# A change to a kernel

A Trainium2 kernel in raw Bass. Each change is traced through the code before it is run; then its result is given, and at the end why.

## The inputs

From the reference program:

~~~python
D_MODEL = 1024
BATCH = 1
SEQ = 256
DEPTH = 2
GRID_W = 64
CTX_LEN = 256
Q_BLOCK = 128
ROPE_THETA = 10000.0
EPS = 1e-6
MLA_HEADS = 4
MLA_Q_LORA = 256
MLA_KV_LORA = 128
MLA_NOPE = 64
MLA_ROPE = 32
MLA_V = 64
MLA_QK = MLA_NOPE + MLA_ROPE
MLA_IN = MLA_Q_LORA + MLA_KV_LORA + MLA_ROPE
GQA_Q_HEADS = 4
GQA_KV_HEADS = 2
GQA_GROUP = GQA_Q_HEADS // GQA_KV_HEADS
GQA_HEAD_DIM = 64
GQA_IN = (GQA_Q_HEADS + 2 * GQA_KV_HEADS) * GQA_HEAD_DIM
ML_HEADS = 4
ML_HEAD_DIM = 64
ML_WIDTH = ML_HEADS * ML_HEAD_DIM
ML_CHUNK = 64
ML_IN = 4 * ML_WIDTH + 4 * ML_HEADS
HY_WIDTH = 256
HY_ORDER = 2
HY_BANDS = 16
HY_FEAT = 1 + 2 * HY_BANDS
HY_HIDDEN = 64
HY_IN = (HY_ORDER + 1) * HY_WIDTH
HY_DECAY_TARGET = 1e-2
HY_SHORT_PCT = 0.3
HY_LONG_PCT = 1.5
N_BRANCH = 4
BRANCH_W = 256
GATE_IN = N_BRANCH * D_MODEL
IN_OFFSETS = (MLA_IN, MLA_IN + GQA_IN, MLA_IN + GQA_IN + ML_IN, MLA_IN + GQA_IN + ML_IN + HY_IN)
D_IN = MLA_IN + GQA_IN + ML_IN + HY_IN + GATE_IN
PEER_HEADS = 8
~~~

The reference program's inputs, by name, type and shape:

~~~text
x: float32 [1, 256, 1024]
c: float32 [1, 1024]
ctx: float32 [1, 256, 1024]
c_ctx: float32 [1024]
ada_w: float32 [2, 1024, 6144]
ada_b: float32 [2, 6144]
norm1: float32 [2, 1024]
norm2: float32 [2, 1024]
w_in: float32 [2, 1024, 6832]
mla_q_norm: float32 [2, 256]
mla_kv_norm: float32 [2, 128]
mla_w_uq: float32 [2, 256, 384]
mla_w_ukv: float32 [2, 128, 512]
mla_qk_norm_q: float32 [2, 96]
mla_qk_norm_k: float32 [2, 96]
gqa_qk_norm_q: float32 [2, 64]
gqa_qk_norm_k: float32 [2, 64]
ml_gate_b: float32 [2, 4, 4]
ml_norm: float32 [2, 4, 64]
hy_conv: float32 [2, 3, 768]
hy_w1: float32 [2, 33, 64]
hy_b1: float32 [2, 64]
hy_freq: float32 [2, 2, 64]
hy_w2: float32 [2, 64, 64]
hy_b2: float32 [2, 64]
hy_w3: float32 [2, 64, 1024]
hy_bias: float32 [2, 2, 256]
w_branch: float32 [2, 4, 256, 1024]
w_out: float32 [2, 1024, 1024]
peer_wq: float32 [2, 1024, 2048]
peer_subkeys: float32 [2, 8, 2, 128, 128]
peer_u: float32 [2, 16384, 1024]
peer_v: float32 [2, 16384, 1024]
~~~

## The kernel

This version passes the check below. Parts that the changes do not touch are left out, as marked.

~~~python
from contextlib import ExitStack, contextmanager
import concourse.bass as bass
from concourse import mybir
F32 = mybir.dt.float32
F32R = mybir.dt.float32r
U32 = mybir.dt.uint32
ALU = mybir.AluOpType
ACT = mybir.ActivationFunctionType
AX = mybir.AxisListType
P = 128
D = 1024
KD = D // P
# ... lines 13 to 21 left out
MLA_QK = MLA_NOPE + MLA_PE
GQA_Q, GQA_KV, HD = 4, 2, 64
ML_H = 4
ML_W = ML_H * HD
HY_W = 256
# ... lines 27 to 41 left out
def stage(nc, *names):
    NUMBER[0] += 1
    sems = [nc.alloc_semaphore(f"{n}_{NUMBER[0]}") for n in names]
# ... lines 45 to 71 left out
    for v, at in ((V_N1, KD), (V_N2, 4 * KD)):
# ... lines 73 to 96 left out
def begin(nc, m, d):
    rows = [small_vectors(d, l) for l in range(LAYERS)]
    N = len(rows[0])
    with ExitStack() as ctx:
# ... lines 101 to 113 left out
        def _(sp):
            sp.dma_start(crow[0:KD, :], d["c"].rearrange("o (k p) -> (o k) p", p=P)).then_inc(c_in, 16)
            sp.dma_start(crow[KD:, :], d["c_ctx"].rearrange("(k p) -> k p", p=P)).then_inc(c_in, 16)
            sp.dma_start(m.sq[:, :, :], d["k_square"].rearrange("(c p) n -> p c n", p=P)).then_inc(consts_in, 16)
# ... lines 118 to 125 left out
            for at, n, w, src, c0 in rows[0][:N // 2]:
                sp.dma_start(vrow[0][at:at + n, c0:c0 + w], src).then_inc(vecs_in, 16)
            for at, n, w, src, c0 in rows[1][:N // 2]:
                sp.dma_start(vrow[1][at:at + n, c0:c0 + w], src).then_inc(vecs_in, 16)
        @block.tensor
        def _(pe):
            pe.wait_ge(consts_in, 16)
            pe.wait_ge(c_in, 32)
            nc.tensor.transpose(m.ps[:, 7, 0:2 * KD], crow[:, :], m.sq[0:2 * KD, C_ID, 0:2 * KD]).then_inc(c_turned, 1)
# ... lines 135 to 161 left out
            for l in range(LAYERS):
                nc.tensor.transpose(m.ps[:, l, 0:P], vrow[l][:, :], m.sq[:, C_ID, :]).then_inc(vecs_turned, 1)
        @block.scalar
        def _(act):
            act.wait_ge(zeroed, LAYERS)
            for at, n, w, src, c0 in rows[0][N // 2:]:
                act.dma_start(vrow[0][at:at + n, c0:c0 + w], src).then_inc(vecs_in, 16)
            for at, n, w, src, c0 in rows[1][N // 2:]:
                act.dma_start(vrow[1][at:at + n, c0:c0 + w], src).then_inc(vecs_in, 16)
            act.wait_ge(c_copied, 1)
            nc.scalar.activation(cexp[:, :], craw[:, :], ACT.Exp, scale=-1.0).then_inc(c_exp, 1)
            for r in range(2):
                act.wait_ge(m_mult, r + 1)
                nc.scalar.copy(row[:, r, :], m.ps[:, 4 + r, 0:MCH]).then_inc(m_out, 1)
                if r == 0:
                    for k in range(KD):
                        act.wait_ge(tok_turned, k + 1)
                        nc.scalar.copy(m.resid[:, k, :], m.ps[:, k % 4, :]).then_inc(resid_by_act, 1)
            for r in range(2):
# ... lines 181 to 183 left out
                nc.scalar.copy(dst, src).then_inc(m_placed, 1)
        @block.vector
        def _(dve):
# ... lines 187 to 205 left out
T = 256
class Part:
    after = ()
# ... lines 209 to 224 left out
    at = [((j + 0.5) / len(s), n, x) for n, s in enumerate(strings) for j, x in enumerate(s)]
    return [x for _, _, x in sorted(at, key=lambda a: a[:2])]
class Sems:
# ... lines 228 to 230 left out
    def __call__(self, *names):
        NUMBER[0] += 1
        got = [self.nc.alloc_semaphore(f"{n}_{NUMBER[0]}") for n in names]
        self.owned += got
        return got
def perform(nc, sems, plan):
    with nc.Block() as block:
        @block.sync
        def _(sp):
# ... lines 240 to 242 left out
        def _(pool):
# ... lines 244 to 246 left out
        def _(pe):
# ... lines 248 to 250 left out
        def _(act):
# ... lines 252 to 254 left out
        def _(dve):
# ... lines 256 to 259 left out
class Modulation(Part):
    STEPS = 7
    RING = 2
    def __init__(self, nc, sems, m, rounds, raw, row, bank):
        self.nc, self.m, self.rounds, self.raw, self.row, self.bank = nc, m, rounds, raw, row, bank
        self.ticks = self.STEPS * len(rounds)
        self.mult, self.out, self.turned, self.placed, *self.ins = sems(
            "m_mult", "m_out", "m_turned", "m_placed", *[f"m_in{r}" for r in range(self.RING)])
    def load(self, pool, j):
        if j >= self.RING:
            pool.wait_ge(self.mult, j - self.RING + 1)
        weights, lo, _ = self.rounds[j // 4]
# ... lines 272 to 282 left out
    def tensor(self, pe, i):
# ... lines 284 to 296 left out
        if s == 5:
# ... lines 298 to 301 left out
            ins.then_inc(self.turned, 1)
    def scalar(self, act, i):
        nc, m = self.nc, self.m
        r, s = divmod(i, self.STEPS)
        if s == 4:
            act.wait_ge(self.mult, 4 * (r + 1))
            if r >= 1:
                act.wait_ge(self.turned, r)
            nc.scalar.copy(self.row[:, :], m.ps[:, self.bank, 0:MCH]).then_inc(self.out, 1)
        if s == 6:
            _, lo, products = self.rounds[r]
            act.wait_ge(self.turned, r + 1)
            src = m.ps[:, self.bank, 0:MCH].rearrange("p (b q c) -> p q b c", b=MCH // P, q=MQ)[:, :, :, 0:2]
            dst = products[:, lo // P:lo // P + MROUND // P, :].rearrange("p (q b) r -> p q b r", q=MQ)
            nc.scalar.copy(dst, src).then_inc(self.placed, 1)
class Norm(Part):
    ticks = 6
    def __init__(self, nc, sems, m, mod, at, lo, h, rs, bank, after=()):
        self.nc, self.m, self.mod, self.at, self.lo, self.h, self.rs, self.bank = nc, m, mod, at, lo, h, rs, bank
        self.kind, self.after = (1 if lo < CTX else 0), after
        self.own = sems.own
        self.steps, self.lined, self.normed = sems("n_steps", "n_lined", "n_normed")
        self.SUMMED, self.SCALED, self.ROOTED = KD + 1, KD + 2, KD + 3
    def scalar(self, act, i):
# ... lines 326 to 333 left out
        if i == 5:
            for k in range(KD):
                act.wait_ge(self.lined, k + 1)
                nc.scalar.activation(h[:, k, :], h[:, k, :], ACT.Identity,
                                     bias=self.mod[:, self.at + k, self.kind:self.kind + 1]).then_inc(self.normed, 1)
# ... lines 339 to 362 left out
class Projection(Part):
    def __init__(self, nc, sems, m, w_in, bias, f, kv, s, full, ring, gbias, banks, after, room=()):
        self.nc, self.m, self.f, self.ring, self.gbias, self.banks, self.after = nc, m, f, ring, gbias, banks, after
# ... lines 366 to 416 left out
        self.done = [(self.act_out, (self.n + 1) // 2), (self.dve_out, self.n // 2)]
        self.freed = [(self.mult, self.first[-1]), (self.mult, self.n)]
        self.last = (len(self.chunks) - 1) % 2
    def load(self, sp, c):
        if c >= 2:
            sp.wait_ge(self.mult, self.first[c - 1])
        c0, n = self.chunks[c]
        sp.dma_start(self.ring[:, c % 2, :, 0:n], self.w_in[:, :, c0:c0 + n]).then_inc(self.ins[c % 2], 16)
# ... lines 425 to 437 left out
        c, at, n, b, dsts = self.groups[i]
# ... lines 439 to 457 left out
    def out_of(self, i):
        _, _, n, b, dsts = self.groups[i]
        ps, bank = self.m.ps, self.banks[i % 2]
# ... lines 461 to 482 left out
class Heads(Part):
    def __init__(self, nc, sems, m, vec, d, l, f, kv, s, full, x, banks, after):
        self.nc, self.m, self.vec, self.d, self.l, self.f, self.kv = nc, m, vec, d, l, f, kv
        self.s, self.full, self.x, self.banks, self.after = s, full, x, banks, after
# ... lines 487 to 508 left out
        self.done = [(self.x_done, self.n), (self.v_out, 1)]
# ... lines 510 to 519 left out
    def tile(self, buf, j):
        _, rows, a, _, _, _ = self.tiles[j]
# ... lines 522 to 524 left out
    def scalar(self, act, i):
        nc, m, x, kv, f = self.nc, self.m, self.x, self.kv, self.f
        if i == 0:
            self.enter(act)
            for j, (lat, _) in enumerate(self.lats):
                nc.scalar.activation(x.sq[:, j, :], lat, ACT.Square).then_inc(self.lat_steps, 1)
# ... lines 531 to 534 left out
        if i == 4:
            nc.scalar.copy(kv.km[64:96, :, self.cols], f.kpe[64:96, :].unsqueeze(1).to_broadcast([32, MLA_H, T])
                           ).then_inc(self.kpe_out, 1)
        if 6 <= i < 6 + MLA_H:
# ... lines 539 to 541 left out
            if self.full:
                nc.scalar.copy(f.qm[0:MLA_QK, h, :], m.ps[0:MLA_QK, bank, 0:T])
            nc.scalar.copy(kv.km[0:MLA_NOPE, h, self.cols], m.ps[0:MLA_NOPE, bank, T:2 * T]).then_inc(self.up_out, 1)
        for j, s in self.hop(i):
            t, rows, a, _, _, _ = self.tiles[j]
# ... lines 547 to 554 left out
            if s == 2:
# ... lines 556 to 558 left out
                nc.scalar.activation(self.tile(x.rs2, j), m.ps[0:rows, self.banks[0], 0:a * T], ACT.Sqrt,
                                     scale=1.0 / (MLA_QK if rows == MLA_QK else HD), bias=m.eps[0:rows, :]
                                     ).then_inc(self.x_root, 1)
    def tensor(self, pe, i):
        nc, m, x = self.nc, self.m, self.x
        X = self.banks
        if i == 1:
            self.enter(pe)
            pe.wait_ge(self.lat_steps, self.SQUARED)
            if self.full:
                for j in range(2):
                    nc.tensor.matmul(m.ps[:, X[0], 0:T], m.sq[:, C_ONES, :], x.sq[:, j, :], start=(j == 0),
                                     stop=(j == 1))
            nc.tensor.matmul(m.ps[:, X[0], T:2 * T], m.sq[:, C_ONES, :], x.sq[:, len(self.lats) - 1, :], start=True,
                             stop=True).then_inc(self.lat_steps, 1)
        W = MLA_NOPE + MLA_V
        if 5 <= i < 5 + MLA_H:
# ... lines 576 to 581 left out
            if self.full:
                for k in range(2):
                    nc.tensor.matmul(m.ps[0:MLA_QK, X[h % 2], 0:T], x.wuq[:, k, h * MLA_QK:(h + 1) * MLA_QK],
                                     x.lat[:, k, :], start=(k == 0), stop=(k == 1))
            nc.tensor.matmul(m.ps[0:MLA_NOPE, X[h % 2], T:2 * T], x.wukv[:, h * W:h * W + MLA_NOPE],
                             x.lat[:, len(self.lats) - 1, :], start=True, stop=True).then_inc(self.up_mult, 1)
        if i == 9:
            pe.wait_ge(self.up_out, MLA_H - 1)
            vcols = x.wukv.rearrange("p (h c) -> p h c", h=MLA_H)[:, :, MLA_NOPE:]
            for b in range(2):
                ins = nc.tensor.matmul(m.ps[:, X[0], b * T:b * T + T], x.lat[:, len(self.lats) - 1, b * P:(b + 1) * P],
                                       vcols, start=True, stop=True)
            ins.then_inc(self.v_mult, 1)
        for j, s in self.hop(i):
            _, rows, a, _, _, rot = self.tiles[j]
            if s == 1:
# ... lines 598 to 602 left out
                ones = m.sq[0:rows, C_BONES if rows == P else C_ONES, 0:rows]
                nc.tensor.matmul(m.ps[0:rows, X[0], 0:a * T], ones, self.tile(x.sq2, j), start=True, stop=True
                                 ).then_inc(self.x_sum, 1)
            if s == 4 and self.rotary:
# ... lines 607 to 611 left out
                nc.tensor.matmul(m.ps[0:rows, X[1], 0:a * T], m.sq[0:rows, rot, 0:rows], self.tile(x.xn, j), start=True,
                                 stop=True).then_inc(self.x_rot, 1)
    def vector(self, dve, i):
        nc, m, x, vec = self.nc, self.m, self.x, self.vec
# ... lines 616 to 623 left out
        if i == 4:
# ... lines 625 to 627 left out
            for j, (lat, v) in enumerate(self.lats):
                last = j == len(self.lats) - 1
                nc.vector.scalar_tensor_tensor(out=x.lat[:, j, :], in0=lat, scalar=vec[:, v:v + 1],
                                               in1=x.rs[:, T:] if last else x.rs[:, 0:T], op0=ALU.mult, op1=ALU.mult
                                               ).then_inc(self.lat_steps, 1)
        if i == 10:
            dve.wait_ge(self.v_mult, 1)
            nc.vector.tensor_copy(self.kv.vm[:, 2 * self.s:2 * self.s + 2, :].rearrange("p b n -> p (b n)"),
                                  m.ps[:, self.banks[0], :]).then_inc(self.v_out, 1)
        for j, s in self.hop(i):
            t, rows, a, v, table, _ = self.tiles[j]
            if s == 3:
# ... lines 640 to 642 left out
                ins = nc.vector.scalar_tensor_tensor(out=out, in0=t, scalar=vec[0:rows, v:v + 1],
# ... lines 644 to 652 left out
                xc = x.xc[0:rows, 0:a * T].rearrange("p (a t) -> p a t", a=a)
                got = m.ps[0:rows, self.banks[1], 0:a * T].rearrange("p (a t) -> p a t", a=a)
                self.own.step(nc.vector.tensor_tensor(xc, got, table_of(table + 1), ALU.mult))
                self.own.link(nc.vector.tensor_tensor(t, self.heads_of(x.xn, j), table_of(table), ALU.mult))
                nc.vector.tensor_tensor(t, t, xc, ALU.add).then_inc(self.x_done, 1)
                dve.wait_ge(self.x_done, j + 1)
class Attention(Part):
    EVERY = 3
    def __init__(self, nc, sems, m, f, kv, s, x, banks, after):
        self.nc, self.m, self.f, self.x, self.after = nc, m, f, x, after
        self.S, self.TB, self.V = banks
# ... lines 664 to 686 stand in the diff
        nc, m, x, n = self.nc, self.m, self.x, self.keys
# ... lines 688 to 738 stand in the diff
            self.enter(dve)
        for u, s in self.hop(i):
            if s == 1:
                dve.wait_ge(self.scored, u + 1)
                self.own.link(nc.vector.reduce_max(x.st[:, 2, u:u + 1], m.ps[:, self.S, 0:n], axis=AX.X))
                nc.vector.tensor_scalar(x.st[:, 0, u:u + 1], x.st[:, 2, u:u + 1], -self.units[u][0], None, ALU.mult
                                        ).then_inc(self.maxed, 1)
# ... lines 746 to 751 stand in the diff
    A = 8
    def __init__(self, nc, sems, m, vec, f, kv, s, x, banks, after):
        self.nc, self.m, self.vec, self.f, self.kv, self.s, self.x, self.after = nc, m, vec, f, kv, s, x, after
        self.DB, self.S, self.TB, self.V = banks
        self.ps_of = (2 * s, 2 * s + 1)
        self.nblk = 2 * s + 2
        self.combos = [(dr, pi) for dr in range(2) for pi in range(2)]
        self.units = [(dr, h, pi) for dr in range(2) for h in range(ML_H) for pi in range(2)]
        self.n = len(self.units)
        self.E0 = self.A + self.EVERY * (self.n - 1) + 8
        self.ticks = self.E0 + 8
        (self.f_steps, self.row_steps, self.sum_steps, self.chosen, self.o_gate, self.decayed, self.scored, self.maxed,
         self.exped, self.den_exp, self.weighed, self.turned, self.turn_out, self.summed, self.h_done, self.y_steps
         ) = sems("f_steps", "row_steps", "sum_steps", "chosen_rows", "o_gate", "decayed", "scored", "maxed", "exped",
                  "den_exp", "weighed", "turned", "turn_out", "summed", "h_done", "y_steps")
# ... lines 767 to 770 left out
        self.done = [(self.y_steps, self.Y_OUT)]
# ... lines 772 to 775 left out
    def tensor(self, pe, i):
        nc, m, x, kv, f = self.nc, self.m, self.x, self.kv, self.f
        ident, ones = m.sq[:, C_ID, :], m.sq[:, C_ONES, :]
# ... lines 779 to 781 left out
        if i == 5:
            pe.wait_ge(self.f_steps, self.NEG_F)
            L = self.nblk * 2 * ML_H
            for a, left in enumerate((m.sq[:, C_TRI_F, :], m.sq[:, C_TRI_B, :], ones)):
# ... lines 786 to 789 left out
            for c, (dr, pi) in enumerate(self.combos):
# ... lines 791 to 793 left out
                for j, b in enumerate(self.blocks(dr, pi)):
# ... lines 795 to 797 left out
                    if q == p:
                        terms.append((x.nlf[:, b, own], m.sq[:, tri[dr], :]))
                    else:
                        terms.append((x.lf[:, b, own], m.sq[:, strict[dr], :]))
# ... lines 802 to 809 left out
        for u, s in self.hop(i):
            dr, h, pi = self.units[u]
            c, seen = 2 * dr + pi, self.blocks(dr, pi)
            n, half = len(seen) * P, 64 * (h % 2)
            if s == 0:
# ... lines 815 to 817 left out
                else:
                    pe.wait_ge(self.exped, u)
# ... lines 820 to 822 left out
                nc.tensor.matmul(m.ps[:, self.DB, j * P:(j + 1) * P], ident, m.sq[:, neg[dr], :], start=False, stop=True
                                 ).then_inc(self.decayed, 1)
            if s == 2:
# ... lines 826 to 840 left out
                ins.then_inc(self.scored, 1)
            if s == 4:
                pe.wait_ge(self.weighed, u + 1)
                if u >= 1:
                    pe.wait_ge(self.turn_out, u)
                for j in range(len(seen)):
                    ins = nc.tensor.transpose(m.ps[:, self.TB, j * P:(j + 1) * P], x.a[:, j * P:(j + 1) * P], ident)
                ins.then_inc(self.turned, 1)
            if s == 6:
                pe.wait_ge(self.turn_out, u + 1)
                if u >= 1:
                    pe.wait_ge(self.h_done, u)
                for j, b in enumerate(seen):
                    ins = nc.tensor.matmul(m.ps[:, self.V, 0:HD], x.at[:, j * P:(j + 1) * P],
                                           kv.mv[:, b, h * HD:(h + 1) * HD], start=(j == 0), stop=(j == len(seen) - 1))
                ins.then_inc(self.summed, 1)
        if i == self.E0 + 5:
            pe.wait_ge(self.y_steps, self.Y_DONE)
            for g in range(2):
                for b in range(2):
                    ins = nc.tensor.transpose(m.ps[:, self.TB, g * T + b * P:g * T + (b + 1) * P],
                                              x.hh[:, b, g * P:(g + 1) * P], ident)
            ins.then_inc(self.y_steps, 1)
    def scalar(self, act, i):
        nc, m, x = self.nc, self.m, self.x
        if i == 1:
            self.enter(act)
            act.wait_ge(self.f_steps, self.ABS)
            nc.scalar.activation(x.af, x.af, ACT.Exp, scale=-1.0).then_inc(self.f_steps, 1)
# ... lines 870 to 874 left out
        if i == 6:
            act.wait_ge(self.row_steps, self.ROWED)
            for c, (dr, pi) in enumerate(self.combos):
                own, n = slice(32 * c, 32 * c + ML_H), len(self.blocks(dr, pi)) * P
                nc.scalar.copy(x.rows[own, 0:n], m.ps[own, self.DB, 0:n]).then_inc(self.row_steps, 1)
        for u, s in self.hop(i):
            n = len(self.blocks(*self.units[u][0::2])) * P
            if s == 2:
                act.wait_ge(self.maxed, u + 1)
                if u >= 1:
                    act.wait_ge(self.weighed, u)
                nc.scalar.activation(x.w[:, 0:n], m.ps[:, self.DB, 0:n], ACT.Exp, bias=x.st[:, 1, u:u + 1]
                                     ).then_inc(self.exped, 1)
                nc.scalar.activation(x.st[:, 2, u:u + 1], x.st[:, 0, u:u + 1], ACT.Exp, scale=-1.0
                                     ).then_inc(self.den_exp, 1)
            if s == 5:
                act.wait_ge(self.turned, u + 1)
                if u >= 1:
                    act.wait_ge(self.summed, u)
                nc.scalar.copy(x.at[:, 0:n], m.ps[:, self.TB, 0:n]).then_inc(self.turn_out, 1)
# ... lines 895 to 897 left out
    def vector(self, dve, i):
        nc, m, x, kv, own = self.nc, self.m, self.x, self.kv, self.own
        if i == 0:
# ... lines 901 to 905 left out
            for c in range(len(self.combos)):
                ins = nc.vector.tensor_copy(
                    x.pick[32 * c:32 * c + ML_H, :, :],
                    m.sq[32 * c:32 * c + ML_H, C_ID, 32 * c:32 * c + ML_H].unsqueeze(2).to_broadcast([ML_H, ML_H, P]))
# ... lines 910 to 932 left out
        for u, s in self.hop(i):
# ... lines 934 to 937 left out
            if s == 1:
# ... lines 939 to 942 left out
                nc.vector.tensor_tensor(x.st[:, 1, u:u + 1], prefix, x.st[:, 0, u:u + 1], ALU.subtract
                                        ).then_inc(self.maxed, 1)
            if s == 3:
                dve.wait_ge(self.exped, u + 1)
                dve.wait_ge(self.scored, u + 1)
                if u >= 1:
                    dve.wait_ge(self.turned, u)
                nc.vector.tensor_tensor_reduce(x.a[:, 0:n], x.w[:, 0:n], m.ps[:, self.S, 0:n], HD ** -0.5, 0.0, ALU.mult,
                                               ALU.add, x.st[:, 4, u:u + 1]).then_inc(self.weighed, 1)
# ... lines 952 to 958 left out
            if s == 7:
                own.meet()
                dve.wait_ge(self.summed, u + 1)
# ... lines 962 to 970 left out
        if i == self.E0:
# ... lines 972 to 974 left out
            nc.vector.tensor_scalar(x.nr, x.nr, 1.0 / HD, EPS, ALU.mult, ALU.add).then_inc(self.y_steps, 1)
# ... lines 976 to 982 left out
        if i == self.E0 + 7:
            dve.wait_ge(self.y_steps, self.Y_TURNED)
            for g in range(2):
                nc.vector.tensor_scalar(self.f.yT[:, 2, g, :], m.ps[:, self.TB, g * T:(g + 1) * T],
                                        self.vec[:, V_MLN + g:V_MLN + g + 1], None, ALU.mult).then_inc(self.y_steps, 1)
SEQ = 256
KF = SEQ // P
# ... lines 990 to 993 left out
class Filters(Part):
    ticks = 21
    def __init__(self, nc, sems, m, vec, d, l, x, spectra, banks, after=()):
        self.nc, self.m, self.vec, self.d, self.l, self.x, self.after = nc, m, vec, d, l, x, after
        self.spectra, self.banks = spectra, banks
# ... lines 999 to 1002 left out
    def sync(self, sp, i):
# ... lines 1004 to 1012 left out
        if i == 20:
            sp.wait_ge(self.s_out, 4)
            sp.dma_start(self.spectra, x.spec.rearrange("p r k c -> p (r k c)")).then_inc(self.stored, 16)
# ... lines 1016 to 1056 left out
    def scalar(self, act, i):
# ... lines 1058 to 1067 left out
        if 18 <= i < 20:
            r = i - 18
            for kt in range(KF):
                act.wait_ge(self.s_mult, 2 * r + kt + 1)
                nc.scalar.copy(x.spec[:, r, kt, :], m.ps[:, self.banks[kt], :]).then_inc(self.s_out, 1)
    def vector(self, dve, i):
        nc, m, x, own, vec = self.nc, self.m, self.x, self.own, self.vec
# ... lines 1075 to 1117 left out
class Hyena(Part):
    ticks = 18
    def __init__(self, nc, sems, m, vec, d, f, x, spectra, banks, after):
        self.nc, self.m, self.vec, self.d, self.f, self.x, self.after = nc, m, vec, d, f, x, after
        self.spectra, self.banks = spectra, banks
        (self.k_in, self.conv_done, self.z_turned, self.z_out, self.z_mult, self.zf_out, self.yf_done, self.y_mult,
         self.y_out) = sems("k_in", "conv_done", "z_turned", "z_out", "z_mult", "zf_out", "yf_done", "y_mult", "y_out")
        self.own = sems.own
        self.done = [(self.y_out, 4)]
    def sync(self, sp, i):
        x = self.x
        if i == 0:
            self.enter(sp)
            sp.dma_start(x.dft, self.d["k_dft"].rearrange("c (a p) n -> p c a n", p=P)).then_inc(self.k_in, 16)
            sp.dma_start(x.spec.rearrange("p r k c -> p (r k c)"), self.spectra).then_inc(self.k_in, 16)
    def hop(self, i):
        return [(o, i - 4 - 7 * o) for o in range(2) if 0 <= i - 4 - 7 * o < 7]
    def tensor(self, pe, i):
# ... lines 1136 to 1138 left out
        for o, s in self.hop(i):
            if s == 0:
                pe.wait_ge(self.conv_done, 1)
                src = x.cv if o == 0 else x.zt
                if o == 1:
                    pe.wait_ge(self.y_out, 2)
# ... lines 1145 to 1171 left out
    def scalar(self, act, i):
        nc, m, x = self.nc, self.m, self.x
        for o, s in self.hop(i):
            if s == 1:
# ... lines 1176 to 1178 left out
                nc.scalar.copy(x.z.rearrange("p a c -> p (a c)"), m.ps[:, self.banks[0], :]).then_inc(self.z_out, 1)
            if s == 3:
                for r in range(2):
# ... lines 1182 to 1184 left out
                    nc.scalar.copy(x.zf[:, r, :], m.ps[:, self.banks[1 + r], :]).then_inc(self.zf_out, 1)
    def vector(self, dve, i):
# ... lines 1187 to 1205 left out
        for o, s in self.hop(i):
# ... lines 1207 to 1222 left out
            if s == 6:
                dve.wait_ge(self.y_mult, o + 1)
                src = x.cv if o == 0 else x.zt
                for c in range(2):
# ... lines 1227 to 1231 left out
                    nc.vector.tensor_tensor(out, x.zt[:, c, :], x.cv[:, 2 + 2 * o + c, :], ALU.mult
                                            ).then_inc(self.y_out, 1)
STEPS = [(i, k) for i in range(N_BRANCH) for k in range(KD)]
class Gates(Part):
    LOT = 4
    ticks = len(STEPS) + 2
    def __init__(self, nc, sems, m, w_in, f, ring, sig, banks, after, branches, room=None, flip=0):
        self.room_for, self.flip = room if room else [after, after], flip
        self.nc, self.m, self.f, self.ring, self.sig, self.banks, self.after = nc, m, f, ring, sig, banks, after
# ... lines 1241 to 1249 left out
        at = O_GATE + 256 * c
# ... lines 1251 to 1271 left out
    def scalar(self, act, i):
        nc, j, L = self.nc, i - 1, self.LOT
        if 0 <= j < len(STEPS):
# ... lines 1275 to 1279 left out
            nc.scalar.copy(self.sig[:, j % self.room, :], self.m.ps[:, self.banks[j % 2], 0:T]).then_inc(self.out, 1)
# ... lines 1281 to 1285 left out
class Branches(Part):
    ticks = len(STEPS) + 1
    def __init__(self, nc, sems, m, w_branch, f, wb, acc, pr, banks, after, ready):
        self.nc, self.m, self.w, self.f, self.wb, self.acc, self.pr, self.banks = nc, m, w_branch, f, wb, acc, pr, banks
        self.after, self.ready = after, ready
# ... lines 1291 to 1295 left out
        i, half = divmod(c, 2)
# ... lines 1297 to 1323 left out
    def vector(self, dve, t):
# ... lines 1325 to 1341 left out
        nc.vector.tensor_tensor(self.pr[:, n % 2, :], sig, got, ALU.mult).then_inc(self.prod_done, 1)
# ... lines 1343 to 1348 left out
        self.nc, self.m, self.mod, self.acc, self.ring, self.lo, self.banks, self.after = (
            nc, m, mod, acc, ring, lo, banks, after)
# ... lines 1351 to 1353 left out
        self.done = [(self.out, KD)]
# ... lines 1355 to 1392 left out
class Peer(Part):
# ... lines 1394 to 1396 left out
        self.after = after
        self.QB, self.TB = banks
# ... lines 1399 to 1416 left out
        self.normed = []
# ... lines 1418 to 1498 left out
    def ask_scores(self, pe, n):
# ... lines 1500 to 1509 left out
        for part in range(2):
            for c in range(2):
# ... lines 1512 to 1515 left out
                if part == 0 and c == 0:
                    pe.wait_ge(self.wq_in[0], 16 * (s + 1))
                    if self.head(w) == 0:
                        pe.wait_ge(self.normed[p].normed, KD)
# ... lines 1520 to 1542 left out
        for half, at in ((0, -2), (1, 0)):
            t, r = divmod(n - at, 128)
            if r == 0 and 0 <= t < self.n // 128:
                self.free_turns(pe)
                pe.wait_ge(self.normed[t // 2].normed, KD)
# ... lines 1548 to 1552 left out
        for half, at in ((0, 155), (1, 157)):
# ... lines 1554 to 1580 left out
    def copy_scores(self, act, n):
        nc, m, x = self.nc, self.m, self.x
        w = self.window(n, -26)
        if w is not None:
# ... lines 1585 to 1587 left out
            nc.scalar.copy(x.skT.rearrange("p c n -> p (c n)"), m.ps[:, self.TB, 0:2 * P]).then_inc(self.sk_out, 1)
        w = self.window(n, -22)
        if w is not None:
            if self.tile(w) % 2 == 0:
# ... lines 1592 to 1596 left out
                nc.scalar.copy(x.q1[:, self.head(w), :, :], got[:, :, 1, :]).then_inc(self.q_out, 1)
        w = self.window(n, -20)
        if w is not None:
# ... lines 1600 to 1602 left out
            nc.scalar.copy(x.sc.rearrange("p c j -> p (c j)"), m.ps[:, self.QB, 0:2 * P]).then_inc(self.s_out, 1)
# ... lines 1604 to 1608 left out
        if r == 0 and 0 <= t < self.n // 128:
            for half in range(2):
# ... lines 1611 to 1613 left out
                nc.scalar.copy(x.ht[:, half * BANK:(half + 1) * BANK], m.ps[:, self.TB, :]).then_inc(self.h_out, 1)
# ... lines 1615 to 1646 left out
    def dot(self, dve, n):
# ... lines 1648 to 1658 left out
        for half, at in ((0, 156), (1, 158)):
            t, r = divmod(n - at, 128)
            if r == 0 and 0 <= t < self.n // 128:
                dve.wait_ge(self.o_turned, 2 * t + half + 1)
                lo, kind = self.passes[t // 2] + (t % 2) * P, self.kind[t // 2]
                for k in range(4):
                    kk = 4 * half + k
                    ins = nc.vector.scalar_tensor_tensor(
                        out=m.resid[:, kk, lo:lo + P], in0=m.ps[:, self.TB, k * P:(k + 1) * P],
# ... lines 1668 to 1670 left out
    def next_choice(self, dve, n):
# ... lines 1672 to 1675 left out
        if self.choosing is not None and next(self.choosing, "done") == "done":
            self.choosing = None
        w = self.window(n, -5)
        if w is not None:
            dve.wait_ge(self.g_exp, w + 1)
            self.own.link(nc.vector.tensor_reduce(x.dn, x.ex, axis=AX.X, op=ALU.add))
# ... lines 1682 to 1713 left out
    def choose(self, dve, w):
# ... lines 1715 to 1761 left out
        for c in range(2):
            own.step(nc.vector.tensor_tensor(
                x.eq[:, c, :, :], x.partf[:, c, :].unsqueeze(2).to_broadcast([P, TOPK, TOPK]),
                m.sq[:, C_IOTA:C_IOTA + 1, 0:TOPK].to_broadcast([P, TOPK, TOPK]), ALU.is_equal))
# ... lines 1766 to 1771 left out
        own.link(nc.vector.tensor_reduce(x.key, x.eq, axis=AX.X, op=ALU.add))
# ... lines 1773 to 1794 left out
class Finished(Part):
    ticks = 1
    def __init__(self, nc, sems, vec, mod, products, lo, hi, placed, n):
        self.nc, self.own, self.vec, self.mod, self.products = nc, sems.own, vec, mod, products
        self.lo, self.hi, self.placed, self.n = lo, hi, placed, n
        self.finished, = sems("finished")
        self.done = [(self.finished, 1)]
    def vector(self, dve, i):
        dve.wait_ge(self.placed, self.n)
        finish_modulation(self.nc, self.vec, self.own, self.mod, self.products, self.lo, self.hi)
        dve.sem_inc(self.finished, 1)
def cut(arena, at, *shape):
    n = 1
    for a in shape:
        n *= a
    flat = arena[:, at:at + n]
    if len(shape) == 1:
        return flat
    if len(shape) == 2:
        return flat.rearrange("p (a b) -> p a b", a=shape[0])
    if len(shape) == 3:
        return flat.rearrange("p (a b c) -> p a b c", a=shape[0], b=shape[1])
    return flat.rearrange("p (a b c e) -> p a b c e", a=shape[0], b=shape[1], c=shape[2])
FRONT = 9216
def front_memory(arena):
    f = Mem()
    f.h, f.yT = cut(arena, 0, KD, T), cut(arena, 2048, N_BRANCH, 2, T)
    f.cq, f.ckv, f.kpe, f.gq = cut(arena, 4096, 2, T), cut(arena, 4608, T), cut(arena, 4864, T), cut(arena, 5120, 2, T)
    f.mq, f.mo, f.hy = cut(arena, 5632, 2, T), cut(arena, 6144, 2, ML_W), cut(arena, 6656, 6, T)
    f.qm = cut(arena, 8192, MLA_H, T)
    return f
def heads_memory(arena, at):
    x = Mem()
    x.sq, x.rs, x.lat = cut(arena, at, 3, T), cut(arena, at + 768, 2 * T), cut(arena, at + 1280, 3, T)
    x.sq2, x.rs2, x.xn = cut(arena, at + 2048, 2, 512), cut(arena, at + 3072, 2, 512), cut(arena, at + 4096, 2, 512)
    x.xc, x.wuq = cut(arena, at + 5120, 512), cut(arena, at + 5632, 2, MLA_H * MLA_QK)
    x.wukv, x.rope = cut(arena, at + 6400, MLA_H * (MLA_NOPE + MLA_V)), cut(arena, at + 6912, 4, T)
    return x
# ... lines 1833 to 1838 stand in the diff
    x.pick, x.rows, x.og = cut(arena, at, ML_H, P), cut(arena, at + 512, 512), cut(arena, at + 1024, 2, ML_W)
    x.w, x.a, x.at = cut(arena, at + 1536, 512), cut(arena, at + 2048, 512), cut(arena, at + 2560, 512)
    x.hh, x.h2 = cut(arena, at + 3072, 2, ML_W), cut(arena, at + 3584, 2, ML_W)
    x.lf, x.nlf, x.af = (cut(arena, at + 4096 + 32 * j, nblk, 2 * ML_H) for j in range(3))
    x.sums, x.ft = cut(arena, at + 4192, 3, nblk, 2 * ML_H), cut(arena, at + 4288, 2, 2, ML_H)
    x.st, x.nr = cut(arena, at + 4304, 6, 16), cut(arena, at + 4400, 2, ML_H)
    return x
def filter_memory(arena, at):
    x = Mem()
    x.feat, x.w1, x.w2 = cut(arena, at, SEQ)[0:33], cut(arena, at + 256, 64)[0:33], cut(arena, at + 320, 64)[0:64]
    x.w3, x.dec = cut(arena, at + 384, 4 * HY_W)[0:64], cut(arena, at + 1408, KF, HY_W)
    x.dft = cut(arena, at + 1920, 2, KF, SEQ)
# ... lines 1851 to 1855 left out
def hyena_memory(arena, dft, at):
    x = Mem()
    x.dft, x.spec, x.cv = cut(arena, dft, 4, KF, SEQ), cut(arena, at, 2, KF, 2 * HY_W), cut(arena, at + 2048, 6, T)
    x.z, x.zf, x.yf = cut(arena, at + 3584, KF, HY_W), cut(arena, at + 4096, 2, 512), cut(arena, at + 5120, 2, 512)
    x.tmp, x.zt = cut(arena, at + 6144, 512), cut(arena, at + 6656, 2, T)
    return x
def alone(nc, m, d, l, s, kv, spectra, rounds):
    RING, MODR, SIG, X = FRONT, FRONT + 4352, FRONT + 8704, FRONT + 16896
    with sbuf(nc, "arena", [P, X + 12416], F32) as arena, sbuf(nc, "gbias", [1, T + 16], F32) as gbias:
        sems = Sems(nc)
        f, lo = front_memory(arena), s * T
        vec, mod = m.vec[l], m.mod[l]
        ring = cut(arena, RING, 2, KD, 272)
        norm = Norm(nc, sems, m, mod, 0, lo, f.h, cut(arena, SIG, T), 4)
        proj = Projection(nc, sems, m, d["w_in"][l], d["ml_gate_b"][l:l + 1].rearrange("o a h -> o (a h)"), f, kv, s, True,
                          ring, gbias[:, :], (0, 1), [(norm.normed, KD)])
        ready, side = [(norm.normed, KD)], []
        if rounds:
            side = Modulation(nc, sems, m, rounds, cut(arena, MODR, 2, 2, MROUND), cut(arena, MODR + 4096, MCH), 7)
            rest0 = Finished(nc, sems, m.vec[0], m.mod[0], m.products[0], 2 * KD, 6 * KD, side.placed, 4)
            rest1 = Finished(nc, sems, m.vec[1], m.mod[1], m.products[1], 0, 6 * KD, side.placed, 10)
            filt = Filters(nc, sems, m, vec, d, l, filter_memory(arena, X), spectra, (2, 3))
# ... lines 1878 to 1884 stand in the diff
                          cut(arena, X + 8704, 2, T), (6, 7), attn.done + conv.done,
                          [attn.done, attn.done, lstm.done, conv.done])
        gates = Gates(nc, sems, m, d["w_in"][l], f, ring, cut(arena, SIG, 32, T), (0, 1), proj.done, branch,
                      [[proj.freed[0]], [proj.freed[1]]], 1 - proj.last)
        branch.gates = gates
        merged = Merged(nc, sems, m, mod, d["w_out"][l], branch.acc, ring, lo, (2, 3),
                        [(branch.acc_done, len(STEPS)), (gates.mult, len(STEPS))] + lstm.done,
                        [(gates.mult, len(STEPS))])
        g, b = whole(gates), whole(branch)
        plan = []
        if rounds:
# ... lines 1896 to 1901 left out
        plan += braid(whole(attn), whole(conv), g[14:22])
# ... lines 1903 to 1905 left out
def weighed(string, at, end, cost):
    total = sum(cost(x) for x in string)
    places, done = [], 0.0
    for x in string:
        places.append((at + (end - at) * done / total, x))
        done += cost(x)
    return places
def among(main, *placed):
    at = [(n, 0, 0, x) for n, x in enumerate(main)]
    for s in placed:
        at += [(n, 1, j, x) for j, (n, x) in enumerate(s)]
    return [x for *_, x in sorted(at, key=lambda a: a[:3])]
COST = {Norm: 2.0, Projection: 3.5, Heads: 1.8, Attention: 1.1, Mlstm: 1.1, Hyena: 3.3, Gates: 3.3, Branches: 1.0,
# ... lines 1919 to 1921 left out
def experts_beside(nc, m, d, l, kv, spectra):
    Z = FRONT
    with ExitStack() as ctx:
        sb = lambda name, shape, dt=F32: ctx.enter_context(sbuf(nc, name, shape, dt))[tuple(slice(None) for _ in shape)]
        arena, gbias = sb("arena", [P, Z + 8192]), sb("gbias", [1, T + 16])
        h2, x = sb("h2", [P, KD, T]), peer_memory(sb, 2)
        sems = Sems(nc)
        f = front_memory(arena)
        vec, mod = m.vec[l], m.mod[l]
# ... lines 1931 to 1935 left out
        proj = Projection(nc, sems, m, d["w_in"][l], bias(l), f, kv, 1, True, ring, gbias[:, :], (4, 5),
                          [(norm.normed, KD)])
        heads = Heads(nc, sems, m, vec, d, l, f, kv, 1, True, heads_memory(arena, Z), (6, 7),
                      proj.done + [(norm2c.normed, KD)])
        attn = Attention(nc, sems, m, f, kv, 1, attention_memory(arena, Z), (4, 5, 6), heads.done)
        lstm = Mlstm(nc, sems, m, vec, f, kv, 1, mlstm_memory(arena, Z, NB), (4, 5, 6, 7), attn.done)
        conv = Hyena(nc, sems, m, vec, d, f, hyena_memory(arena, 4096, Z), spectra, (4, 5, 6), lstm.done)
        branch = Branches(nc, sems, m, d["w_branch"][l], f, cut(arena, 6144, 2, 2, 512), cut(arena, 4096, KD, T),
                          cut(arena, Z + 7168, 2, T), (6, 7), conv.done, [[], [], [], []])
        gates = Gates(nc, sems, m, d["w_in"][l], f, cut(arena, Z, 2, KD, 256), cut(arena, Z + 4096, 12, T), (4, 5),
                      conv.done, branch)
# ... lines 1947 to 1950 left out
        norm2l = Norm(nc, sems, m, mod, 3 * KD, CTX, h2, cut(arena, 2048, T), 6,
                      merged.done + [(peer.q_mult, 16), (peer.h_turned, 4)])
        peer.normed = [norm2c, norm2l]
        g, b = whole(gates), whole(branch)
        string = whole(norm) + whole(proj) + whole(heads) + whole(attn) + whole(lstm) + whole(conv)
        string += g[:8] + braid(g[8:], b[:len(g) - 8]) + b[len(g) - 8:] + whole(merged) + whole(norm2l)
        first = weighed(string, 2 * (HEAD - 20), 2 * (HEAD + 222), cost)
        products = (Projection, Hyena, Gates, Branches, Merged)
        beside = lambda n: type(max((a for a in first if a[0] <= n), key=lambda a: a[0], default=first[0])[1][0])
        peer.share([v for v in range(256) if v % 3 == 2 and beside(2 * (HEAD + v + peer.LV)) in products])
        vec, mod = m.vec[l + 1], m.mod[l + 1]
        norm_n = Norm(nc, sems, m, mod, 0, 0, f.h, cut(arena, 2560, T), 6, [(norm2l.normed, KD), (peer.o_added, 4)])
        proj_n = Projection(nc, sems, m, d["w_in"][l + 1], bias(l + 1), f, kv, 0, False, ring, gbias[:, :], (4, 5),
                            [(norm_n.normed, KD)], [(norm_n.normed, KD)])
        heads_n = Heads(nc, sems, m, vec, d, l + 1, f, kv, 0, False, heads_memory(arena, Z), (6, 7), proj_n.done)
        filt = Filters(nc, sems, m, vec, d, l + 1, filter_memory(arena, 2048), spectra, (4, 5), heads_n.done)
# ... lines 1967 to 1969 left out
def experts(nc, m, d, l):
    with ExitStack() as ctx:
        sb = lambda name, shape, dt=F32: ctx.enter_context(sbuf(nc, name, shape, dt))[tuple(slice(None) for _ in shape)]
        h2, rs, x = sb("h2", [P, KD, T]), sb("rs", [P, T]), peer_memory(sb, 1)
        sems = Sems(nc)
        norm = Norm(nc, sems, m, m.mod[l], 3 * KD, CTX, h2, rs[:, :], 7)
        peer = Peer(nc, sems, m, m.mod[l], d, l, [CTX], h2, x, (2, 3), [])
        peer.normed = [norm]
        perform(nc, sems, among(whole(peer), [(0, t) for t in whole(norm)]))
def build(nc, d, out):
    NUMBER[:] = [0, 0]
    m = Mem()
    kv = Mem()
    with ExitStack() as ctx:
        sb = lambda name, shape: ctx.enter_context(sbuf(nc, name, shape, F32))
        m.ps = ctx.enter_context(nc.psum_tensor("ps", [P, BANKS, BANK], F32))
        m.sq = sb("squares", [P, C_N, P])
        m.resid = sb("resid", [P, KD, TOK])
        m.cond = sb("cond", [P, KD, 32])
        m.vec = [sb("vec", [P, V_ROWS]) for _ in range(LAYERS)]
        m.mod = [sb("mod", [P, 6 * KD, 2]) for _ in range(LAYERS)]
        m.products = [sb("mod_products", [P, 6 * KD, 2]) for _ in range(LAYERS)]
        m.eps = sb("eps", [P, 1])
        kv.km, kv.vm = sb("km", [P, MLA_H, TOK]), sb("vm", [P, NB, MLA_H * MLA_V])
        kv.gk, kv.gv = sb("gk", [P, TOK]), sb("gv", [P, NB, P])
        kv.mk, kv.mv, kv.mg = sb("mk", [P, 2, TOK]), sb("mv", [P, NB, ML_W]), sb("mg", [P, NB, 4 * ML_H])
        spectra = nc.dram_tensor("spectra", (P, 4 * KF * HY_W), F32, kind="Internal").ap()
# ... lines 1997 to 1999 left out
        alone(nc, m, d, 0, 0, kv, spectra, rounds)
        experts_beside(nc, m, d, 0, kv, spectra)
        alone(nc, m, d, 1, 1, kv, spectra, [])
        experts(nc, m, d, 1)
        store(nc, m, out)
def store(nc, m, out):
    with ExitStack() as ctx:
        tok = ctx.enter_context(sbuf(nc, "tok", [P, 2, D], F32))
        block, turned, copied, stored = ctx.enter_context(stage(nc, "turned", "copied", "stored"))
        @block.tensor
        def _(pe):
            for b in range(2):
                for k in range(KD):
                    ins = nc.tensor.transpose(m.ps[:, 2 * b + k // 4, (k % 4) * P:(k % 4 + 1) * P],
                                              m.resid[:, k, CTX + b * P:CTX + (b + 1) * P], m.sq[:, C_ID, :])
                    if k % 4 == 3:
                        ins.then_inc(turned, 1)
        @block.scalar
        def _(act):
            for i in range(4):
                act.wait_ge(turned, i + 1)
                nc.scalar.copy(tok[:, i // 2, (i % 2) * 512:(i % 2) * 512 + 512], m.ps[:, i, :]).then_inc(copied, 1)
        @block.sync
        def _(sp):
# ... lines 2024 to 2030 left out
def _constants():
# ... lines 2032 to 2036 left out
    for name, base, half, n in (("m", MLA_NOPE, 8, 2), ("g", 0, 16, 4)):
# ... lines 2038 to 2044 left out
    square = np.concatenate([
        r == c, np.ones((P, P)), r // HD == c // HD, r <= c, r >= c, r > c, r < c,
# ... lines 2047 to 2051 left out
    for i, (base, half, reps) in enumerate(((MLA_NOPE, 8, 1), (0, 16, 2))):
# ... lines 2053 to 2084 left out
~~~

## The check

Each version is built for the chip and then run in the instruction-level simulator with its race detector on. The run must end, and the outputs must be finite and agree with the reference within bounds. A version can fail by a data race, a semaphore race, a deadlock, NaN or inf, wrong values, a read of memory that it has not written, or a refusal by the build. The simulator fills memory that was never written with NaN and refuses most reads of bytes that still belong to an earlier tile. The race detector takes semaphore waits and drains, with what follows from them, as order. Queue order serves between TensorE's matmuls and transposes, except in the row-tile case below; on another engine it does not order a compute instruction's write after an earlier compute instruction's read, whatever the distance. It also counts as data races, when nothing orders them, two engines on one PSUM bank and 32-partition quadrant, reads included; two matmuls from different row tiles of one tiling mode into one bank and quadrant; and two Pool instructions in which different Q7 cores both read or both write the same 16 partitions, the cores being counted from each operand's start partition. A wait on an engine's compute instruction covers its earlier compute instructions. Most reads of SBUF or PSUM bytes last written under another tensor's name are refused, padding included.

## Change 1, to the kernel above

~~~diff
--- before.py
+++ after.py
@@ -664,23 +664,23 @@
         self.keys = (s + 1) * T
         self.units = []
         for h in range(4):
-            half = 64 * (h % 2)
             for b in range(2):
                 q = slice(b * P, (b + 1) * P)
                 self.units.append((MLA_QK ** -0.5, f.qm[0:MLA_QK, h, q], kv.km[0:MLA_QK, h, 0:self.keys],
-                                   kv.vm, h * HD, f.yT[half:half + 64, 0, h // 2, q], half))
+                                   kv.vm, h * HD, x.y[:, b, h * HD:(h + 1) * HD]))
         for h in range(4):
-            half, g = 64 * (h % 2), h // 2
+            g = h // 2
             for b in range(2):
                 q = slice(b * P, (b + 1) * P)
                 self.units.append((HD ** -0.5, f.gq[64 * g:64 * g + 64, h % 2, q], kv.gk[64 * g:64 * g + 64, 0:self.keys],
-                                   kv.gv, g * HD, f.yT[half:half + 64, 1, h // 2, q], half))
+                                   kv.gv, g * HD, x.y[:, b, h * HD:(h + 1) * HD]))
         self.n = len(self.units)
         self.ticks = self.EVERY * (self.n - 1) + 9
-        (self.scored, self.maxed, self.exped, self.inverted, self.normed, self.turned, self.turn_out, self.summed, self.y_out
-         ) = sems("scored", "maxed", "exped", "inverted", "normed", "turned", "turn_out", "summed", "y_out")
+        (self.scored, self.maxed, self.exped, self.inverted, self.turned, self.turn_out, self.summed, self.rowed,
+         self.y_turned, self.y_out) = sems("scored", "maxed", "exped", "inverted", "turned", "turn_out", "summed", "rowed",
+                                           "y_turned", "y_out")
         self.own = sems.own
-        self.done = [(self.y_out, self.n)]
+        self.done = [(self.y_out, 2)]
     def hop(self, i):
         return [(u, i - self.EVERY * u) for u in range(self.n) if 0 <= i - self.EVERY * u <= 8]
     def tensor(self, pe, i):
@@ -688,51 +688,57 @@
         if i == 0:
             self.enter(pe)
         for u, s in self.hop(i):
-            _, q, k, v, c0, _, half = self.units[u]
+            _, q, k, v, c0, _ = self.units[u]
             if s == 0:
                 if u >= 1:
                     pe.wait_ge(self.exped, u)
                 nc.tensor.matmul(m.ps[:, self.S, 0:n], q, k, start=True, stop=True).then_inc(self.scored, 1)
-            if s == 5:
-                pe.wait_ge(self.normed, u + 1)
+            if s == 3:
+                pe.wait_ge(self.exped, u + 1)
                 if u >= 1:
                     pe.wait_ge(self.turn_out, u)
+                if u >= 10:
+                    pe.wait_ge(self.y_out, 1)
                 for j in range(n // P):
                     ins = nc.tensor.transpose(m.ps[:, self.TB, j * P:(j + 1) * P], x.pr[:, u % 2, j * P:(j + 1) * P],
                                               m.sq[:, C_ID, :])
                 ins.then_inc(self.turned, 1)
-            if s == 7:
+            if s == 5:
                 pe.wait_ge(self.turn_out, u + 1)
                 if u >= 1:
-                    pe.wait_ge(self.y_out, u)
+                    pe.wait_ge(self.rowed, u)
                 for j in range(n // P):
-                    ins = nc.tensor.matmul(m.ps[half:half + 64, self.V, 0:P], v[:, j, c0:c0 + HD],
-                                           x.pt[:, u % 2, j * P:(j + 1) * P], start=(j == 0), stop=(j == n // P - 1))
+                    ins = nc.tensor.matmul(m.ps[:, self.V, 0:HD], x.pt[:, u % 2, j * P:(j + 1) * P], v[:, j, c0:c0 + HD],
+                                           start=(j == 0), stop=(j == n // P - 1))
                 ins.then_inc(self.summed, 1)
+            if s == 7 and u % 8 == 7:
+                pe.wait_ge(self.rowed, u + 1)
+                pe.wait_ge(self.turn_out, min(u + 3, self.n))
+                for a in range(2):
+                    for b in range(2):
+                        ins = nc.tensor.transpose(m.ps[:, self.TB, a * T + b * P:a * T + (b + 1) * P],
+                                                  x.y[:, b, a * P:(a + 1) * P], m.sq[:, C_ID, :])
+                ins.then_inc(self.y_turned, 1)
     def scalar(self, act, i):
         nc, m, x, n = self.nc, self.m, self.x, self.keys
         if i == 2:
             self.enter(act)
         for u, s in self.hop(i):
-            scale, _, _, _, _, y, half = self.units[u]
             if s == 2:
                 act.wait_ge(self.maxed, u + 1)
                 if u >= 2:
                     act.wait_ge(self.turned, u - 1)
                 nc.scalar.activation(x.pr[:, u % 2, 0:n], m.ps[:, self.S, 0:n], ACT.Exp, bias=x.st[:, 0, u:u + 1],
-                                     scale=scale, accum_out=x.st[:, 1, u:u + 1]).then_inc(self.exped, 1)
+                                     scale=self.units[u][0], accum_out=x.st[:, 1, u:u + 1]).then_inc(self.exped, 1)
             if s == 4:
-                act.wait_ge(self.inverted, u + 1)
-                nc.scalar.activation(x.pr[:, u % 2, 0:n], x.pr[:, u % 2, 0:n], ACT.Copy, scale=x.st[:, 1, u:u + 1]
-                                     ).then_inc(self.normed, 1)
-            if s == 6:
                 act.wait_ge(self.turned, u + 1)
                 if u >= 2:
                     act.wait_ge(self.summed, u - 1)
                 nc.scalar.copy(x.pt[:, u % 2, 0:n], m.ps[:, self.TB, 0:n]).then_inc(self.turn_out, 1)
-            if s == 8:
-                act.wait_ge(self.summed, u + 1)
-                nc.scalar.copy(y, m.ps[half:half + 64, self.V, 0:P]).then_inc(self.y_out, 1)
+            if s == 8 and u % 8 == 7:
+                act.wait_ge(self.y_turned, u // 8 + 1)
+                nc.scalar.copy(self.f.yT[:, u // 8, :, :].rearrange("p a t -> p (a t)"), m.ps[:, self.TB, :]
+                               ).then_inc(self.y_out, 1)
     def vector(self, dve, i):
         nc, m, x, n = self.nc, self.m, self.x, self.keys
         if i == 1:
@@ -746,6 +752,13 @@
             if s == 3:
                 dve.wait_ge(self.exped, u + 1)
                 nc.vector.reciprocal(x.st[:, 1, u:u + 1], x.st[:, 1, u:u + 1]).then_inc(self.inverted, 1)
+            if s == 6:
+                dve.wait_ge(self.summed, u + 1)
+                dve.wait_ge(self.inverted, u + 1)
+                if u >= 8:
+                    dve.wait_ge(self.y_turned, 1)
+                nc.vector.tensor_scalar(self.units[u][5], m.ps[:, self.V, 0:HD], x.st[:, 1, u:u + 1], None, ALU.mult
+                                        ).then_inc(self.rowed, 1)
 ORDER = {0: (0, 1, 2, 3), 1: (1, 0, 3, 2)}
 class Mlstm(Part):
     EVERY = 3
@@ -1833,6 +1846,7 @@
 def attention_memory(arena, at):
     x = Mem()
     x.pr, x.pt, x.st = cut(arena, at, 2, 512), cut(arena, at + 1024, 2, 512), cut(arena, at + 2048, 3, 16)
+    x.y = cut(arena, at + 2096, 2, T)
     return x
 def mlstm_memory(arena, at, nblk):
     x = Mem()
@@ -1878,7 +1892,7 @@
             ready = [(filt.stored, 16)]
         heads = Heads(nc, sems, m, vec, d, l, f, kv, s, True, heads_memory(arena, X), (2, 3), proj.done + ready)
         attn = Attention(nc, sems, m, f, kv, s, attention_memory(arena, X), (2, 3, 4), heads.done)
-        conv = Hyena(nc, sems, m, vec, d, f, hyena_memory(arena, X + 2096, X + 4144), spectra, (5, 6, 7),
+        conv = Hyena(nc, sems, m, vec, d, f, hyena_memory(arena, X + 2608, X + 4656), spectra, (5, 6, 7),
                      heads.done + (rest1.done if rounds else []))
         lstm = Mlstm(nc, sems, m, vec, f, kv, s, mlstm_memory(arena, X, 2 * s + 2), (2, 3, 4, 5), attn.done + conv.done)
         branch = Branches(nc, sems, m, d["w_branch"][l], f, cut(arena, X + 6656, 2, 2, 512), cut(arena, X + 4608, KD, T),
~~~

### Trace

1. The diff, hunk by hunk.
 - Hunk 1 (`__init__`): each unit tuple drops `half`. Its last item becomes `x.y[:, b, h * HD:(h + 1) * HD]`, 64 columns of SBUF. Semaphore `normed` goes; `rowed` and `y_turned` come. `done` becomes `(y_out, 2)`.
 - Hunk 2 (`tensor`): transposes into bank TB move from hop step 5 to 3, and the value product from 7 to 5. The product is now `[128, 64]` in bank V. A new step 7 for u = 7 and 15 transposes `x.y` into TB.
 - Hunk 2 (`scalar`): the normalising activation is removed, the `pt` copy moves from step 6 to 4, and a new step 8 copies TB into `f.yT`.
 - Hunk 3 (`vector`): a new step 6 scales bank V by `st[:, 1, u]` into the unit's `x.y`.
 - Hunk 4: `x.y` is cut at +2096, 512 columns.
 - Hunk 5: Hyena's memory in `alone` moves up by 512.

2. Memory. `x.y` covers at+2096 to at+2608. The end of `st` is 2048 + 3·16 = 2096, so there is no overlap inside attention. Hyena's `dft` is now X+2608 to X+4656 (4·2·256 = 2048), and the rest starts at X+4656 and ends at X+4656+6656+512 = X+11824, below X+12416. In `experts_beside` the arena has 8192 columns after Z and attention needs 2608; Hyena there enters after `lstm.done`. No space fault. The region of `x.y` lay in Heads' `sq2`, and DVE enters attention at tick 1 after `heads.done`. That closes.

3. Operand shapes. The value product takes `x.pt[:, u % 2, j * P:(j + 1) * P]`, keys by queries, as stationary, and `v[:, j, c0:c0 + HD]`, keys by 64, as moving. The result is 128 queries by 64, one bank. The DVE `tensor_scalar` reads one PSUM tensor and a `[P, 1]` SBUF scalar, and writes SBUF. The Trainium skill's PSUM page bars two PSUM tensor inputs to a VectorE instruction, and there is one. The `yT` copy is `[P, 512]` fp32, one bank. All legal.

4. Algebra. Unnormalised exponentials are multiplied by v, and each query row is then scaled by the reciprocal of its sum. Queries sit on partitions both in `st` and in V, so the scale is per partition as required. Transposing `x.y[:, b, a*P:(a+1)*P]` puts heads 2a and 2a+1 on partitions 0-63 and 64-127, at `yT[:, branch, a, b*P:]`. This equals the old placement `half = 64 * (h % 2)`, index `h // 2`. Values hold.

5. First trips. Hop gives s = i − 3u, listed by rising u. On TensorE the scores of u fall at tick 3u, the transposes at 3u+3, the products at 3u+5.
 - u = 0: scores at tick 0; DVE max at 1; ACT exp at 2 waits `maxed` 1; transposes at tick 3 wait `exped` 1; ACT copy at tick 4 waits `turned` 1; product at tick 5 waits `turn_out` 1; DVE scaling at tick 6 waits `summed` 1 and `inverted` 1.
 - u = 1: transposes at tick 6 wait `turn_out` 1; product at tick 8 waits `rowed` 1, given by DVE at tick 6.
 Each wait needs only work issued earlier in its producer's stream. The first trips run.

6. Buffer reuse. ACT's exp of u waits `turned` u−1, so the transposes of u−2 have read `pr[u % 2]`. The `pt` copy waits `summed` u−1, so the product of u−2 has read its slot. Bank TB is refilled only after `turn_out` u, bank V only after `rowed` u. Bank S is rewritten after `exped` u, which follows `maxed` u, so both its readers are done. DVE's in-place reciprocal is covered by `inverted` before the scaling reads it. No race in this part.

7. What went with the removed block: the wait on `inverted` moved to DVE step 6, and `normed` is replaced by `exped` u+1 at the transposes. No printed attention line still waits on the removed `normed`. DVE step 6 for u = 8 (tick 30) waits `y_turned` 1, so `x.y` is not overwritten before the first batch is transposed, provided that batch happens.

8. The new step 7. It runs for u = 7 at tick 3·7+7 = 28 and waits `rowed` 8 and `pe.wait_ge(self.turn_out, min(u + 3, self.n))`, here min(10, 16) = 10. `rowed` 8 comes from DVE at tick 27 and is reachable. Can `turn_out` reach 10? ACT raises it by one per unit, so 10 means units 0 to 9 are all copied.
 - TensorE's transposes: u = 7 at tick 24, u = 8 at tick 27, u = 9 at tick 30.
 - ACT's copy for u = 9 stands at tick 31, behind `act.wait_ge(self.turned, 10)`.
 - The tenth `turned` comes only from TensorE's transposes at tick 30, which stand behind the tick 28 wait in the same stream.
 At tick 28 TensorE has issued transposes for units 0 to 8, nine units, so `turn_out` can rise to 9 and no further.

9. Could another path raise `turn_out` or let tick 30 go first? The only `then_inc(self.turn_out, 1)` of Attention is in the ACT copy. Each Attention object allocates its own semaphores. Braiding with other parts sorts by j within each string, so it keeps attention's ticks in order. The body of `perform` is left out, as is `whole`; a plan of ticks in rising order is what `hop` and the printed waits presuppose. Within tick 28 the hop list is u = 7 (s = 7), u = 8 (s = 4), u = 9 (s = 1); unit 9's transposes are not among them. The Trainium skill's TensorE page lets only LDWEIGHTS be pulled ahead, with MATMULs in program order, and a semaphore wait in the stream holds what follows it.

10. The guard `if u >= 10: pe.wait_ge(self.y_out, 1)` agrees with the same miscount: it supposes unit 9's transposes come before the batch, whereas unit 9 follows it. For u = 15, min(18, 16) = 16 at tick 52, and unit 15's transposes were at tick 48, so that batch would be reachable. Only the first batch fails.

11. Consequence. TensorE stops at `turn_out` ≥ 10 with the value 9. ACT then stops at `turned` ≥ 10 and DVE at `y_turned` ≥ 1 or `summed` 9 (unit 8's product is at tick 29). This happens in the first `alone`, on every schedule. No race, illegal operand or bad read turned up in the printed lines before that point, so the forecast is a deadlock.

Verdict before the run: it deadlocks (chance of passing: 3 in 100).

### Result

The version deadlocked.

~~~text
DeadlockException: Deadlock detected!
simulate(): machine quiescent with 41 timeline(s) still parked — deadlock:
  core 0 I-1471: parked on SemWait { wait: SyncWait { sync_type: semaphore, id: 144, ant_name: Some("turn_out_10"), wait_mode: sem_ge_imm, wait_value: Some(10), wait_reg: None }, receive_overhead_ns: 29 }
  core 0 I-2402: parked on SemWait { wait: SyncWait { sync_type: semaphore, id: 147, ant_name: Some("y_turned_10"), wait_mode: sem_ge_imm, wait_value: Some(1), wait_reg: None }, receive_overhead_ns: 8 }
  core 0 I-2904: parked on SemWait { wait: SyncWait { sync_type: semaphore, id: 145, ant_name: Some("summed_10"), wait_mode: sem_ge_imm, wait_value: Some(9), wait_reg: None }, receive_overhead_ns: 11 }
[cut]
~~~

## Trying a fix

Step 8 found this: `turn_out_10` parked at 10 is TensorE's first batch wait, while `y_turned_10` at 1 and `summed_10` at 9 wait behind it. The batch must count nine copies, and step 10's guard must start at unit 9, which follows it.

~~~diff
--- before.py
+++ after.py
@@ -698,5 +698,5 @@
                 if u >= 1:
                     pe.wait_ge(self.turn_out, u)
-                if u >= 10:
+                if u >= 9:
                     pe.wait_ge(self.y_out, 1)
                 for j in range(n // P):
@@ -714,5 +714,5 @@
             if s == 7 and u % 8 == 7:
                 pe.wait_ge(self.rowed, u + 1)
-                pe.wait_ge(self.turn_out, min(u + 3, self.n))
+                pe.wait_ge(self.turn_out, min(u + 2, self.n))
                 for a in range(2):
                     for b in range(2):
~~~

At tick 28 the batch waits for `turn_out` 9, raised by unit 8's copy from transposes issued at tick 27. Unit 9's transposes at tick 30 wait for `y_out` 1, raised at ACT tick 29, so bank TB is not overwritten early. The last batch still waits for 16. The remaining risk is a fault the deadlock hid, in the moved Hyena memory or in left-out users of the attention semaphores; the printed lines show none. Chance of passing: 90 in 100.

The patched version passed the check.

The run confirms that both changed lines together pass; neither was run alone, and the patched version was not run on a chip. The new count cures the deadlock and gives up nothing of the change. "step 10's guard must start at unit 9" is false: unit 9's transposes already wait for `exped` 10, which ACT raises after the `yT` copy at tick 29. The guard is harmless and adds no order.

## Why change 1 failed

Rule, from the code: a wait can be met only if the increments it counts do not stand behind it. Before the change, TensorE waited for at most the copies of transposes it had already issued: `turn_out` `u` before unit `u`'s transposes, `u + 1` before its product.

A chip would hang too: the Trainium skill's page on debugging hangs names unsatisfiable semaphore waits as a cause. Not run there.

The trace in hindsight. Steps 8 and 9 decided it, and they hold.

Step 11 is false in "ACT then stops at `turned` ≥ 10". ACT meets unit 7's step 8 at tick 29 first and parks at `y_turned` 1, before unit 9's copy at tick 31. Its "`y_turned` ≥ 1 or `summed` 9" for DVE is settled as `summed` 9, the first of the waits in vector step 6.

Step 9 rested partly on the left-out bodies of `perform` and `whole`; the result agrees with the order it assumed.

To carry over. When a batch step is placed between pipelined units on one engine and waits for a count, list which units that engine has issued before that tick and compare their number with the count waited for.
